# A change to a kernel

A Trainium2 kernel in raw Bass. Each change is traced through the code before it is run; then its result is given, and at the end why.

## The inputs

From the reference program:

~~~python
D_MODEL = 1024
BATCH = 1
SEQ = 512
DEPTH = 2
HEAD_DIM = 64
ROT_DIM = HEAD_DIM // 4
ROPE_THETA = 500000.0
NORM_EPS = 1e-6
Q_BLOCK = 128
NEG_INF = -1e30
FORCED = 1e9
NSA_HEADS = 4
NSA_CMP_LEN = 32
NSA_CMP_STRIDE = 16
NSA_CMP_HIDDEN = 256
NSA_SLC_LEN = 64
NSA_TOPK = 16
NSA_WINDOW = 512
NSA_W = NSA_HEADS * HEAD_DIM
S5_GROUPS = 16
S5_GROUP_CH = 16
S5_W = S5_GROUPS * S5_GROUP_CH
S5_STATE = 64
GDN_HEADS = 4
GDN_CONV = 4
GDN_CHUNK = 64
GDN_W = GDN_HEADS * HEAD_DIM
SB_HEADS = 4
SB_W = SB_HEADS * HEAD_DIM
N_BRANCH = 4
BRANCH_W = NSA_W
D_FF = 256 * math.ceil(8 * D_MODEL / (3 * 256))
IN_SPLITS = (NSA_W, 6 * HEAD_DIM, 3 * NSA_HEADS, S5_W, 3 * GDN_W, GDN_HEADS, GDN_HEADS, GDN_W, 3 * SB_W, N_BRANCH * D_MODEL)
D_IN = sum(IN_SPLITS)
IN_OFFSETS = tuple(int(v) for v in np.cumsum(IN_SPLITS)[:-1])
kernel_name = "hybrid_nsa_s5_gdn_stickbreaking_block"
~~~

The reference program's inputs, by name, type and shape:

~~~text
x: float32 [1, 512, 1024]
positions: int32 [1, 512]
attn_norm: float32 [2, 1024]
w_in: float32 [2, 1024, 6804]
nsa_q_norm: float32 [2, 64]
nsa_k_norm: float32 [2, 3, 64]
nsa_cmp_pos: float32 [2, 2, 32, 64]
nsa_cmp_k_w1: float32 [2, 2048, 256]
nsa_cmp_k_w2: float32 [2, 256, 64]
nsa_cmp_v_w1: float32 [2, 2048, 256]
nsa_cmp_v_w2: float32 [2, 256, 64]
s5_lam_re: float32 [2, 16, 64]
s5_lam_im: float32 [2, 16, 64]
s5_log_dt: float32 [2, 16]
s5_b_re: float32 [2, 16, 64, 16]
s5_b_im: float32 [2, 16, 64, 16]
s5_c_re: float32 [2, 16, 16, 64]
s5_c_im: float32 [2, 16, 16, 64]
s5_d: float32 [2, 256]
s5_glu_w: float32 [2, 256, 512]
gdn_conv_w: float32 [2, 4, 768]
gdn_a_log: float32 [2, 4]
gdn_dt_bias: float32 [2, 4]
gdn_o_norm: float32 [2, 64]
w_branch: float32 [2, 4, 256, 1024]
w_out: float32 [2, 1024, 1024]
ffn_norm: float32 [2, 1024]
w_gate: float32 [2, 1024, 2816]
w_up: float32 [2, 1024, 2816]
w_down: float32 [2, 2816, 1024]
~~~

## The kernel

This version passes the check below. Parts that the changes do not touch are left out, as marked.

~~~python
from contextlib import ExitStack
import concourse.bass as bass
import numpy as np
from concourse import mybir
ALU = mybir.AluOpType
ACT = mybir.ActivationFunctionType
AX_X = mybir.AxisListType.X
F32 = mybir.dt.float32
I32 = mybir.dt.int32
BF16 = mybir.dt.bfloat16
F32R = mybir.dt.float32r
P = 128
D = 1024
KT = D // P
S = 512
# ... lines 16 to 46 left out
FILL = {"blocks": [1] * 8, "hidden": 1, "gelu": 1, "gsum": 2, "qk": 1, "grow": 1, "turn": 1, "skq": 1,
        "level": [0] * 6, "chunk": [1] * NT, "oss": 1, "s5": [1] * 8, "glu": 2,
        "sb": [1, 1, 1, 1, 1], "norms": 1, "rot": 2, "nsa": [0, 1, 1, 1, 1, 1, 0, 1]}
BEFORE_GELU = sum(FILL["blocks"]) + FILL["hidden"]
BEFORE_GROW = BEFORE_GELU + FILL["gelu"] + FILL["gsum"] + FILL["qk"]
BEFORE_SKK = BEFORE_GROW + FILL["grow"] + FILL["turn"]
BEFORE_S5 = BEFORE_SKK + FILL["skq"] + sum(FILL["level"]) + sum(FILL["chunk"]) + FILL["oss"]
GLU_AT = BEFORE_S5 + sum(FILL["s5"]) + FILL["glu"]
BEFORE_NSA = GLU_AT + sum(FILL["sb"])
assert BEFORE_NSA + FILL["norms"] + FILL["rot"] + sum(FILL["nsa"]) == len(FILLERS)
SLAB = {}
RAW = [f"ck{i}" for i in range(4)] + [f"cv{i}" for i in range(4)] + ["cw2", "glu"]
def _slabs():
    names = ["small"] + [n for n, _ in FIRST]
    at = [sum(FILL["blocks"][:i + 1]) for i in range(8)] + [BEFORE_GELU + FILL["gelu"], GLU_AT]
# ... lines 62 to 83 left out
def _const_columns():
    at = 0
    for name, n in [("ident", P), ("ones", P), ("blk", P), ("le", P), ("ge", P), ("lt", P), ("negq", P),
                    ("negk", P), ("gt", P), ("lev", 7 * P), ("rot", P), ("freq", 1), ("cneg", NT * NCMP),
# ... lines 88 to 97 left out
ORD = [sum(n not in RAW for n in NAMES[:i]) for i in range(NSLAB + 1)]
# ... lines 99 to 108 left out
def program(nc, a_x, a_pos, a_const, a_pack, a_w, a_gates, a_out):
    with ExitStack() as ctx:
# ... lines 111 to 115 left out
        PS = [ctx.enter_context(nc.psum_tensor(f"bank{i}", [P, 512], F32)) for i in range(8)]
# ... lines 117 to 163 left out
        ident, ones, blk = cst("ident"), cst("ones"), cst("blk")
        lev = cst("lev").rearrange("p (l c) -> p l c", l=7)
# ... lines 166 to 169 left out
        with nc.Block() as block:
# ... lines 171 to 177 left out
            def _(v):
# ... lines 179 to 185 left out
                step(v.tensor_copy(k, cosT[:, :].bitcast(I32)))
                step(v.tensor_scalar(ang, k, cst("freq"), None, ALU.mult))
                step(v.tensor_scalar(r, ang, INV_2PI, ROUND, ALU.mult, ALU.add))
                step(v.tensor_scalar(k, r, ROUND, None, ALU.subtract))
                for c in (C1, C2, C3):
                    step(v.scalar_tensor_tensor(ang, k, -c, ang, ALU.mult, ALU.add))
                step(v.tensor_scalar(ang, ang, -3.1415925, 3.1415925, ALU.max, ALU.min))
                step(v.scalar_tensor_tensor(k, ang, -1.0, ang, ALU.mult, ALU.max))
                step(v.tensor_copy(negm16[:, :], cst("negq")))
                step(v.tensor_copy(id16[:, :], ident))
            @block.scalar
            def _(a):
                a.wait_ge(s_rope, 9)
                a.activation(sinT[:, :], arena[:, 0:512], ACT.Sin).then_inc(s_rope_sin, 1)
                a.activation(cosT[:, :], arena[:, 512:1024], ACT.Sin, bias=TWO_PI / 4, scale=-1.0).then_inc(s_rope_sin, 1)
        slab_loaded = [sem(f"slab_loaded{i}") for i in range(RING)]
        slab_taken = [sem(f"slab_taken{i}") for i in range(RING)]
        gate_stored = [sem(f"gate_stored{i}") for i in range(2)]
        gate_back = [sem(f"gate_back{i}") for i in range(4)]
        q = {n: sem(n) for n in """
            pack_loaded slab_done proj_taken dve_step act_step
            bpad_ready bt_ps bt_taken abc_done sm_ps sm_ready trig_done
            sq_ready ss_ps rstd_ready h_tmp h_high h_ready
            w_high sbv_half
            blocks_ready cmp_nat cmp_nat_ready cmp_hid cmp1_ps  kc_ready
# ... lines 211 to 218 stand in the diff
            gy_ready s5_done
            sbz_ps z_copied nb_ready sp_exp sp_ln sp_ready sp_masked cum_ps d_ready d_masked wexp_ready sbpv_ps sb_done
            qn_ready rot_ps t_sin t_cos rot_ready kdup_ready vt_ps vt_ready
            sc_cmp_ps cmp_arg cmp_exp pc_ready pct_ps pct_ready
            sc_ps nm_ready p_ready pt_ps pt_ready pv_ps onat_ready ot_ps nsa_done
            gate_tanh br_ps br_taken merged_part merged_sum merged_high merged_ready o_high o_low
            xo_ready
            fg_tanh ga_ready hid_tmp hid_high hid_ready dn_taken""".split()}
        pjt = {n: pj[:, TI[n], :] for n in KEPT}
        t2k, t2v = comp[:, 0, :], comp[:, 1, :]
        bk = comp[:, 2, 0:496].rearrange("p (b n) -> p b n", b=16)
        bv = comp[:, 3, 0:496].rearrange("p (b n) -> p b n", b=16)
        def scol(at, n):
            return small[:, at:at + n]
        sm_all = scol(0, 80).rearrange("p (t c) -> p t c", c=20)
        e_sig = scol(80, 64).rearrange("p (t c) -> p t c", c=16)
        sig = scol(144, 64).rearrange("p (t c) -> p t c", c=16)
        xa, na, ea, g16, gc, gl, egc, egl, kdc, bg, la = (scol(208 + 16 * i, 16) for i in range(11))
        s5c = [scol(384 + 8 * i, 8) for i in range(24)]
        def unit(tt, h):
            return (tt // 2) * 8 + (h % 2) * 4 + (tt % 2) * 2 + h // 2
        UNITS = [(tt, h) for b in range(4) for tt in (2 * (b // 2), 2 * (b // 2) + 1) for h in (b % 2, b % 2 + 2)]
        mats = [arena[:, 2048 * i:2048 * (i + 1)].rearrange("p (u c) -> p u c", u=16) for i in range(4)]
        mL, mU, mT, mY = mats
        cv = arena[:, 8192:11264].rearrange("p (t s) -> p t s", t=6)
# ... lines 244 to 257 left out
        def half(h):
            return slice(HD * (h % 2), HD * (h % 2) + HD)
# ... lines 260 to 263 left out
        mL_flat, mU_flat, mT_flat, mY_flat = (arena[:, 2048 * i:2048 * (i + 1)] for i in range(4))
# ... lines 265 to 268 left out
        sqk = mT_flat.rearrange("p (t s) -> p t s", t=4)
# ... lines 270 to 302 left out
        PTN = [sum(m // 2 + 1 for m in range(k)) for k in range(2 * NT + 1)]
# ... lines 304 to 307 left out
        with nc.Fori(0, DEPTH) as layer:
            with nc.Block() as block:
# ... lines 310 to 322 left out
                def _(pe):
                    mm = nc.tensor.matmul
# ... lines 325 to 341 left out
                    def mm3(out, a, b, start, stop):
                        mm(out, a[0], b[0], start=start, stop=False)
                        mm(out, a[0], b[1], start=False, stop=False)
                        return mm(out, a[1], b[0], start=False, stop=stop)
# ... lines 346 to 348 left out
                    ALLP = slice(None)
                    turn = [0]
                    def stream_bank():
                        n = turn[0]
                        turn[0] += 1
# ... lines 354 to 362 left out
                    def values():
                        wv = [[x.rearrange("p k c -> p (k c)").rearrange("p (k c) -> p k c", k=4) for x in slab(n)]
                              for n in ("sbv0", "sbv1")]
                        for tp in range(2):
                            b = stream_bank()
                            for t in range(2):
                                for k in range(KT):
                                    c = slice(P * (2 * tp + t), P * (2 * tp + t) + P)
# ... lines 371 to 378 left out
                    def fill(n):
                        for _ in range(n):
                            name = FILLERS[filled[0]]
                            values() if name == "sbv" else column_tile(name)
                            filled[0] += 1
                    for k in range(KT):
                        pe.wait_ge(q["sq_ready"], k + 1)
                        last = mm(PS[6][:, :], ones, hs[:, k, :], start=(k == 0), stop=(k == KT - 1))
# ... lines 387 to 399 left out
                    for i, (name, _) in enumerate(FIRST):
                        if i:
                            column_tile(name)
                        if i == 1:
                            pe.wait_ge(q["proj_taken"], 1)
                            for t in range(NT):
                                last = nc.tensor.transpose(PS[7][:, 20 * t:20 * t + 20], smT[0:20, P * t:P * t + P],
                                                           ident[0:20, 0:20])
                            last.then_inc(q["sm_ps"], 1)
                    for kv, blocks in enumerate((bk, bv)):
                        for j in range(4):
                            fill(FILL["blocks"][4 * kv + j])
# ... lines 412 to 416 left out
                            for i in range(4 * j, 4 * j + 4):
                                last = mm(PS[6 + kv][0:NCMP, 0:256], blocks[:, i, :], w[:, i % 4, :],
                                          start=(i == 0), stop=(i == 15))
                            raw_used(last, name)
                    fill(FILL["hidden"])
                    pe.wait_ge(q["cmp_nat_ready"], 2)
                    for c in range(4):
                        last = nc.tensor.transpose(PS[5][:, 31 * c:31 * c + 31], cmpT[0:NCMP, P * c:P * c + P],
                                                   ident[0:NCMP, 0:NCMP])
                    last.then_inc(q["cmp_nat"], 1)
                    fill(FILL["gelu"])
                    w = raw_slab("cw2")
                    pe.wait_ge(q["cmp_hid"], 1)
                    for hc in range(2):
                        mm(PS[7][:, 128:159], w[:, P * hc:P * hc + P], cmp_h[:, hc, :], start=(hc == 0), stop=(hc == 1))
                    for hc in range(2):
                        last = mm(PS[7][0:31, 192:256], cmp_h[:, 2 + hc, :], w[:, 256 + HD * hc:256 + HD * hc + HD],
# ... lines 434 to 436 left out
                    mm(PS[7][:, 320:351], blk, kc_s, start=True, stop=True).then_inc(q["head_ss"], 1)
                    def turn_inputs(c):
# ... lines 439 to 443 left out
                        for r in range(2):
                            for t in range(2):
                                last = nc.tensor.transpose(PS[7][:, (2 * r + t) * P:(2 * r + t + 1) * P],
                                                           bpad[:, c, r, 4 * t:4 * t + 4, :].rearrange("p i s -> p (i s)"),
                                                           ident)
                        last.then_inc(q["bt_ps"], 1)
                    fill(FILL["gsum"])
                    pe.wait_ge(q["g_ready"], 1)
                    mm(PS[2][:, 0:16], cst("le"), g16, start=True, stop=True)
                    mm(PS[2][:, 16:32], ones, g16, start=True, stop=True).then_inc(q["gsum_ps"], 1)
                    for i in range(4):
# ... lines 455 to 457 left out
                        mm(PS[3 + i][:, :], blk, mT_flat[:, S * i:S * i + S], start=True, stop=True).then_inc(q["qkss_ps"], 1)
                    fill(FILL["qk"])
                    turn_inputs(0)
                    for b in range(4):
                        pe.wait_ge(q["qk_rstd"], b + 1)
                        for j, (tt, h) in enumerate(UNITS[4 * b:4 * b + 4]):
                            last = mm(PS[3 + b][:, P * j:P * j + P], g16[:, 4 * tt + h:4 * tt + h + 1].broadcast_to([P, P]),
                                      cst("le"), start=True, stop=True)
                        last.then_inc(q["grow_ps"], 1)
                    fill(FILL["grow"])
                    turn_inputs(1)
                    pe.wait_ge(q["qk_ready"], 4)
                    for b in range(4):
                        pe.wait_ge(q["grow_exp"], b + 1)
                        for t in range(2):
                            for i in range(2):
                                tt = 2 * (b % 2) + t
                                last = nc.tensor.transpose(PS[3 + b][:, 256 * t + P * i:256 * t + P * i + P],
                                                           cv[:, 2 + 2 * (b // 2) + i, P * tt:P * tt + P], ident)
                        last.then_inc(q["tr_ps"], 1)
                    fill(FILL["turn"])
                    turn_inputs(2)
                    for other, done in ((2, "skk_ps"), (0, "skq_ps")):
                        for b in range(4):
                            if other == 2:
                                pe.wait_ge(q["tr_taken"], [1, 2, 3, 4][b])
                            else:
                                pe.wait_ge(q["l_part"], b + 1)
                            for j, (tt, h) in enumerate(UNITS[4 * b:4 * b + 4]):
                                last = mm(PS[3 + b][:, P * j:P * j + P], cv[half(h), 2 + h // 2, P * tt:P * tt + P],
                                          cv[half(h), other + h // 2, P * tt:P * tt + P], start=True, stop=True)
                            last.then_inc(q[done], 1)
                    fill(FILL["skq"])
                    turn_inputs(3)
                    for b in range(4):
                        pe.wait_ge(q["at_part"], b + 1)
# ... lines 494 to 545 stand in the diff
                        bank = PS[2 + tt]
                        for h in range(H):
                            last = mm(bank[half(h), P * (h // 2):P * (h // 2) + P], kbg[:, tt, HD * h:HD * h + HD],
                                      mU[:, unit(tt, h), :], start=True, stop=True)
                        last.then_inc(q["wt_ps"], 1)
                    pe.wait_ge(q["wt_ready"], NT)
                    for tt in range(NT):
                        if tt:
                            pe.wait_ge(q["st_ready"], 4 * tt + 1)
                            pe.wait_ge(q["vn_ready"], 2 * tt)
                            pe.wait_ge(q["o_taken"], 2 * tt)
                        else:
                            pe.wait_ge(q["st_ready"], 1)
                        for h in range(H):
                            out = PS[2 + h % 2][:, HD * (h // 2):HD * (h // 2) + HD]
                            mm(out, mU[:, unit(tt, h), :], vb[:, tt, HD * h:HD * h + HD], start=True, stop=False)
                            last = mm(out, wt[half(h), tt, h // 2, :], state[half(h), h // 2, :], start=False, stop=True)
                        last.then_inc(q["vn_ps"], 1)
                        if tt == 0:
                            pe.wait_ge(q["qd_ready"], 8)
                        pe.wait_ge(q["vn_ready"], 2 * tt + 2)
                        for h in range(H):
                            out = PS[6 + h % 2][half(h), P * (h // 2):P * (h // 2) + P]
                            mm(out, state[half(h), h // 2, :], qd[half(h), h // 2, P * tt:P * tt + P], start=True, stop=False)
                            last = mm(out, vn[:, h, :], aT[:, unit(tt, h), :], start=False, stop=True)
                        last.then_inc(q["o_ps"], 1)
                        for h in range(H):
                            out = PS[4 + h % 2][half(h), HD * (h // 2):HD * (h // 2) + HD]
                            last = mm(out, kdec[:, tt, HD * h:HD * h + HD], vn[:, h, :], start=True, stop=True)
                        last.then_inc(q["su_ps"], 1)
                        fill(FILL["chunk"][tt])
                    for i in range(2):
                        pe.wait_ge(q["head_sq"], 1 + i + 1)
                        mm(PS[2 + i][:, :], blk, o_sq[:, i, :], start=True, stop=True).then_inc(q["head_ss"], 1)
                    fill(FILL["oss"])
# ... lines 581 to 583 left out
                    def s5_inputs(i):
# ... lines 585 to 587 left out
                        for r in range(2):
                            for c in range(NT):
                                last = mm(PS[2 + 2 * (i % 2) + r][:, P * c:P * c + P], bt[j:j + 32, c, r, i // 4, :],
                                          pj[j:j + 32, TI["u0"] + i // 4, P * c:P * c + P], start=True, stop=True)
                        last.then_inc(q["bu_ps"], 1)
                    def s5_outputs(k):
                        pe.wait_ge(q["x_ready"], 2 * k + 2)
                        for c in range(NT):
                            out = PS[6 + k // 4][32 * (k % 4):32 * (k % 4) + 32, P * c:P * c + P]
                            for r, (name, m) in enumerate((("cre", 0), ("cim", 2))):
                                w = crot[:, r, c - 1, 32 * k:32 * k + 32] if c else prm(name)[:, 32 * k:32 * k + 32]
                                last = mm(out, w, s5_m(k, m)[:, P * c:P * c + P], start=(r == 0), stop=(r == 1))
                        last.then_inc(q["y5_ps"], 1)
                    s5_inputs(0)
                    for i in range(8):
                        if i < 7:
                            s5_inputs(i + 1)
                        fill(FILL["s5"][i])
# ... lines 606 to 610 left out
                    fill(FILL["glu"])
                    pe.wait_ge(q["gy_ready"], 2)
                    w = raw_slab("glu").rearrange("p (k c) -> p k c", k=2)
                    for m in range(4):
                        for k in range(2):
                            last = mm(PS[4 + m][:, :], w[:, k, P * m:P * m + P], gy[:, k, :], start=(k == 0), stop=(k == 1))
                    raw_used(last, "glu")
                    def sb_scores(n):
# ... lines 619 to 622 left out
                        mm(PS[2 + n % 2][:, 0:S - P * kb], pjt[f"sb{2 + i}"][half(h), P * kb:P * kb + P],
                           pjt[f"sb{i}"][half(h), P * kb:S], start=True, stop=True).then_inc(q["sbz_ps"], 1)
                    def sb_sums(n):
# ... lines 626 to 630 left out
                        for j in range(kb, NT):
                            last = mm(out[:, P * (j - kb):S - P * kb], cst("ge") if j == kb else ones,
                                      sb_sp(h, j)[:, P * j:S], start=(j == kb), stop=(j == NT - 1), skip_group_check=True)
                        last.then_inc(q["cum_ps"], 1)
                    def sb_values(h):
# ... lines 636 to 638 left out
                        for kb in range(NT):
                            last = mm(PS[6 + h % 2][half(h), P * kb:S], sbv[:, kb, HD * h:HD * h + HD],
                                      sb_z(h, kb)[:, P * kb:S], start=(kb == 0), stop=(kb == NT - 1), skip_group_check=True)
                        last.then_inc(q["sbpv_ps"], 1)
                    for h in range(H + 1):
# ... lines 644 to 651 left out
                        fill(FILL["sb"][h])
                        if h:
                            sb_values(h - 1)
                    for i in range(3):
                        pe.wait_ge(q["head_sq"], 3 + i + 1)
                        mm(PS[2 + i][:, :], blk, nsq[:, i, :], start=True, stop=True).then_inc(q["head_ss"], 1)
                    for t in range(NT):
                        last = nc.tensor.transpose(PS[5][:, P * t:P * t + P], pjt["vsvw"][:, P * t:P * t + P], ident)
                    last.then_inc(q["vt_ps"], 1)
                    fill(FILL["norms"])
                    for i in range(3):
                        pe.wait_ge(q["qn_ready"], i + 1)
                        mm(PS[2 + i][:, :], cst("rot"), nqn[:, i, :], start=True, stop=True).then_inc(q["rot_ps"], 1)
                    for par in range(2):
                        for tt in range(NT):
                            for i in range(2):
                                c = NCMP * (2 * tt + i)
                                last = mm(PS[6 + par][:, c:c + NCMP], nqn[HD * par:HD * par + HD, i, P * tt:P * tt + P],
                                          kcT[HD * par:HD * par + HD, :], start=True, stop=True)
                        last.then_inc(q["sc_cmp_ps"], 1)
                    fill(FILL["rot"])
# ... lines 673 to 677 left out
                    def nsa_transpose(m):
                        qt = m // 2
                        pe.wait_ge(q["p_ready"], 4 * m + 4)
                        for kb in range(qt + 1):
# ... lines 682 to 684 left out
                            for h in range(H):
                                last = nc.tensor.transpose(PS[4 + x % 2][:, P * h:P * h + P], nP[m % 2][:, h, P * kb:P * kb + P], ident)
                            last.then_inc(q["pt_ps"], 1)
                    def nsa_scores(m, heads):
                        qt, br = m // 2, m % 2
                        wid = P * (qt + 1)
                        for h in heads:
# ... lines 692 to 695 left out
                            mm(out[:, 0:wid], nqr[half(h), h // 2, P * qt:P * qt + P], kdup[half(h), br, 0:wid],
                               start=True, stop=False, skip_group_check=True)
                            mm(out[:, wid - P:wid], id16[:, :], negm16[:, :], start=False, stop=True,
                               skip_group_check=True).then_inc(q["sc_ps"], 1)
                    def nsa_output(qt):
                        pe.wait_ge(q["onat_ready"], qt + 1)
                        for i in range(2):
                            last = nc.tensor.transpose(PS[6][:, P * i:P * i + P], nO[:, P * i:P * i + P], ident)
                        last.then_inc(q["ot_ps"], 1)
                    nsa_scores(0, range(H))
                    for m in range(2 * NT):
# ... lines 707 to 712 left out
                        if br == 0:
                            if qt:
                                nsa_output(qt - 1)
                            for h in range(H):
                                u = 8 * (h % 2) + 2 * qt + h // 2
                                last = nc.tensor.transpose(PS[7][0:NCMP, P * h:P * h + P], npc[:, u, :], ident)
                            last.then_inc(q["pct_ps"], 1)
                        fill(FILL["nsa"][m])
                        if br == 0:
# ... lines 722 to 724 left out
                            for h in range(H):
                                last = mm(PS[6][:, 256 + HD * h:256 + HD * h + HD], npct[0:NCMP, P * h:P * h + P],
                                          vc[0:NCMP, :], start=True, stop=True)
                        pe.wait_ge(q["pt_ready"], PTN[m] + qt + 1)
                        for h in range(H):
                            for kb in range(qt + 1):
                                last = mm(PS[6 + br][:, HD * h:HD * h + HD], npt[:, kb, P * h:P * h + P],
# ... lines 732 to 757 left out
                    for k in range(KT):
                        pe.wait_ge(q["sq_ready"], KT + k + 1)
                        last = mm(PS[2][:, :], ones, hs2[:, k, :], start=(k == 0), stop=(k == KT - 1))
# ... lines 761 to 794 left out
                def _(a):
# ... lines 796 to 801 left out
                    turn = [0]
                    def stream(name):
                        n = turn[0]
                        turn[0] += 1
# ... lines 806 to 808 left out
                    def high_to(end):
                        while split[0] < end:
# ... lines 811 to 817 left out
                            act(wH[:, ORD[i] % SPLIT], raw[:, i % RING], ACT.Copy).then_inc(q["w_high"], 1)
                    def evacuate(out, name, scale=1.0):
                        act(out, stream(name)[:, :], ACT.Copy, scale=scale).then_inc(q["proj_taken"], 1)
                        high_to(ahead(SLAB[name]))
                    filled = [0]
                    def fill(n):
                        for _ in range(n):
                            name = FILLERS[filled[0]]
                            filled[0] += 1
                            if name == "sbv":
                                for tp in range(2):
                                    if tp == 0:
                                        a.wait_ge(q["sbv_half"], 1)
                                        b = PS[turn[0] % 2]
                                        turn[0] += 1
                                    else:
                                        b = stream("sbv1")
                                    act(sbv[:, 2 * tp:2 * tp + 2, :], b[:, :].rearrange("p (t c) -> p t c", t=2), ACT.Copy)\
                                        .then_inc(q["proj_taken"], 1)
                                high_to(ahead(SLAB["sbv1"]))
                            elif name in TI:
                                evacuate(pjt[name], name, 0.125 if name in ("sb0", "sb1") else 1.0)
                            else:
                                g = int(name[4:])
                                if g >= 2:
                                    a.wait_ge(gate_stored[g % 2], 16 * (g // 2))
                                evacuate(gst[:, g % 2, :], name)
                                a.wait_ge(q["proj_taken"], turn[0])
                                a.dma_start(a_gates[g // 4, :, g % 4, :], gst[:, g % 2, :]).then_inc(gate_stored[g % 2], 16)
# ... lines 847 to 861 left out
                    for k in range(KT):
                        a.wait_ge(q["h_tmp"], k + 1)
                        act(hH[:, k, :], hs[:, k, :], ACT.Copy).then_inc(q["h_high"], 1)
# ... lines 865 to 871 left out
                    act(smT[0:20, :], stream("small")[0:20, :], ACT.Copy).then_inc(q["proj_taken"], 1)
                    high_to(ahead(SLAB["small"]))
                    for i, (name, _) in enumerate(FIRST):
                        if name == "kcvc":
                            b = stream(name)
                            act(t2k[0:HD, :], b[0:HD, :], ACT.Copy)
                            act(t2k[HD:P, 0:S - 1], b[0:HD, 1:S], ACT.Copy)
                            act(t2v[0:HD, :], b[HD:P, :], ACT.Copy)
                            act(t2v[HD:P, 0:S - 1], b[HD:P, 1:S], ACT.Copy).then_inc(q["proj_taken"], 1)
# ... lines 881 to 883 left out
                        if i == 1:
                            a.wait_ge(q["sm_ps"], 1)
                            act(small[:, 0:80], PS[7][:, 0:80], ACT.Copy).then_inc(q["sm_ready"], 1)
# ... lines 887 to 897 left out
                    for j in range(8):
                        fill(FILL["blocks"][j])
# ... lines 900 to 907 left out
                    for kv in range(2):
                        a.wait_ge(q["slab_done"], SLAB[f"c{'kv'[kv]}3"] + 1)
                        act(cmpT[0:NCMP, 256 * kv:256 * kv + 256], PS[6 + kv][0:NCMP, 0:256], ACT.Copy)\
                            .then_inc(q["cmp_nat_ready"], 1)
                    high_to(ahead(SLAB["cv3"]))
                    fill(FILL["hidden"])
                    a.wait_ge(q["cmp_nat"], 1)
                    act(cx, PS[5][:, 0:124], ACT.Copy).then_inc(q["cmp1_ps"], 1)
                    a.wait_ge(q["cmp_arg"], 1)
                    act(ct, ct, ACT.Tanh, scale=GELU_C).then_inc(q["cmp_exp"], 1)
                    fill(FILL["gelu"])
                    a.wait_ge(q["slab_done"], SLAB["cw2"] + 1)
                    step(act(kcT, PS[7][:, 128:159], ACT.Copy))
                    act(vc[0:NCMP, :], PS[7][0:NCMP, 192:256], ACT.Copy)
                    act(kc_s, kcT, ACT.Square).then_inc(q["head_sq"], 1)
                    a.wait_ge(q["head_ss"], 1)
                    rsqrt(kc_r, PS[7][:, 320:351], HD, q["head_rstd"])
                    high_to(ahead(SLAB["cw2"]))
                    fill(FILL["gsum"])
                    for i in range(4):
                        a.wait_ge(q["qkss_ps"], i + 1)
                        last = act(rqk[:, i, :], PS[3 + i][:, :], ACT.Ln, bias=EPS)
                    step(last)
                    for i in range(4):
                        act(rqk[:, i, :], rqk[:, i, :], ACT.Exp, scale=-0.5).then_inc(q["qk_rstd"], 1)
                    fill(FILL["qk"])
                    a.wait_ge(q["gsum_taken"], 1)
                    act(egc, gc, ACT.Exp)
                    act(egl, gl, ACT.Exp)
                    act(kdc, kdc, ACT.Exp).then_inc(q["gexp_ready"], 1)
                    for b in range(4):
                        a.wait_ge(q["args_ready"], b + 1)
                        act(mT_flat[:, S * b:S * b + S], PS[3 + b][:, :], ACT.Exp).then_inc(q["grow_exp"], 1)
# ... lines 941 to 947 stand in the diff
                            .then_inc(q["wt_ready"], 1)
                    for tt in range(NT):
                        a.wait_ge(q["o_ps"], tt + 1)
                        for par in range(2):
                            act(o_raw[HD * par:HD * par + HD, :, P * tt:P * tt + P],
                                PS[6 + par][HD * par:HD * par + HD, 0:256].rearrange("p (i c) -> p i c", i=2), ACT.Copy)\
                                .then_inc(q["o_taken"], 1)
                        fill(FILL["chunk"][tt])
                    a.wait_ge(q["o_taken"], 8)
                    for i in range(2):
                        act(o_sq[:, i, :], o_raw[:, i, :], ACT.Square).then_inc(q["head_sq"], 1)
                    for i in range(2):
                        act(z_th[:, i, :], pjt[f"z{i}"], ACT.Tanh, scale=0.5).then_inc(q["z_tanh"], 1)
                    rsqrts(o_rs, 2, HD, 1)
                    fill(FILL["oss"])
                    a.wait_ge(q["tab_ready"], 1)
                    act(s5_sin, s5_sin, ACT.Sin, scale=SIN_SCALE).then_inc(q["sin_ready"], 1)
                    act(s5_cos, s5_cos, ACT.Sin, scale=-SIN_SCALE, bias=TWO_PI / 4).then_inc(q["sin_ready"], 1)
                    for i in range(8):
                        fill(FILL["s5"][i])
                    for i in range(2):
                        a.wait_ge(q["y5_ready"], i + 1)
                        act(y5b[:, i, :], y5a[:, i, :], ACT.Square).then_inc(q["y5_sq"], 1)
                    for i in range(2):
                        a.wait_ge(q["y5_ready"], 2 + i + 1)
                        act(y5b[:, i, :], y5b[:, i, :], ACT.Tanh, scale=GELU_C).then_inc(q["y5_tanh"], 1)
                    fill(FILL["glu"])
# ... lines 975 to 980 left out
                    for h in range(H + 1):
                        now = range(4 * h, 4 * h + 4) if h < H else ()
                        for n in now:
# ... lines 984 to 987 left out
                            act(z, PS[2 + n % 2][:, 0:S - P * (3 - n % 4)], ACT.Copy).then_inc(q["z_copied"], 1)
# ... lines 989 to 1003 left out
                        fill(FILL["sb"][h])
# ... lines 1005 to 1009 left out
                    act(nvt[:, :, :], PS[5][:, :].rearrange("p (t c) -> p t c", t=4), ACT.Copy).then_inc(q["vt_ready"], 1)
                    fill(FILL["norms"])
                    a.wait_ge(q["rot_ready"], 4)
                    act(kdup[HD:P, 0, :], kdup[0:HD, 0, :], ACT.Copy).then_inc(q["kdup_ready"], 1)
                    act(kdup[0:HD, 1, :], kdup[HD:P, 1, :], ACT.Copy).then_inc(q["kdup_ready"], 1)
                    a.wait_ge(q["cmp_arg"], 2)
                    act(npc_flat, npc_flat, ACT.Exp).then_inc(q["cmp_exp"], 1)
                    fill(FILL["rot"])
# ... lines 1018 to 1026 left out
                    def nsa_store(qt):
                        a.wait_ge(q["ot_ps"], qt + 1)
                        act(nsa_out[:, :, P * qt:P * qt + P], PS[6][:, 0:256].rearrange("p (i c) -> p i c", i=2),
                            ACT.Copy).then_inc(q["nsa_done"], 1)
                    nsa_exps(0, range(H))
                    for m in range(2 * NT):
# ... lines 1033 to 1038 left out
                        fill(FILL["nsa"][m])
# ... lines 1040 to 1045 left out
                    for j in range(8):
                        act(oH[:, j, :], mixed[j // 2][:, j % 2, :], ACT.Copy).then_inc(q["o_high"], 1)
                    for dt in range(KT):
                        a.wait_ge(gate_back[dt % 4], 16 * (dt // 4 + 1))
                        act(gload[:, dt % 4], gload[:, dt % 4], ACT.Tanh, scale=0.5).then_inc(q["gate_tanh"], 1)
                        if dt:
                            a.wait_ge(q["merged_sum"], dt)
                            act(mH[:, dt - 1, :], mtmp[:, (dt - 1) % 2, 0, :], ACT.Copy).then_inc(q["merged_high"], 1)
# ... lines 1054 to 1058 left out
                    act(mH[:, KT - 1, :], mtmp[:, (KT - 1) % 2, 0, :], ACT.Copy).then_inc(q["merged_high"], 1)
# ... lines 1060 to 1065 left out
                    for k in range(KT):
                        a.wait_ge(q["h_tmp"], KT + k + 1)
                        act(hH[:, k, :], hs2[:, k, :], ACT.Copy).then_inc(q["h_high"], 1)
                    for f in range(FT):
# ... lines 1070 to 1075 left out
                        act(hidH[:, f, :], fh[:, f % 2, :], ACT.Copy).then_inc(q["hid_high"], 1)
# ... lines 1077 to 1079 left out
                def _(v):
                    chain = [0]
                    tt_, ts, stt = nc.vector.tensor_tensor, nc.vector.tensor_scalar, nc.vector.scalar_tensor_tensor
                    M, A_, SU = ALU.mult, ALU.add, ALU.subtract
# ... lines 1084 to 1088 left out
                    def low_to(end):
                        while split[0] < end:
# ... lines 1091 to 1093 left out
                            tt_(wL[:, ORD[i] % SPLIT], raw[:, i % RING], wH[:, ORD[i] % SPLIT].bitcast(F32), SU)\
                                .then_inc(slab_taken[i % RING], 1)
                    def low(out, x, high):
                        return tt_(out, x, high.bitcast(F32), SU)
# ... lines 1098 to 1112 left out
                    step(ts(tmp1, tmp1, ROUND, None, SU))
# ... lines 1114 to 1119 left out
                    step(ts(uh, uh, ROUND12, None, SU))
# ... lines 1121 to 1134 left out
                    step(ts(abr, abr, 1.0, None, SU))
# ... lines 1136 to 1141 left out
                    step(tt_(fim, tmp1, tmp2, SU))
                    step(tt_(fim, fim, den, M))
                    def turns(stage, f, g, tmp, t, hi, lo):
                        if stage == 0:
                            step(tt_(tmp, t, hi, M))
                        elif stage == 1:
                            step(ts(g, tmp, ROUND, None, A_))
                            step(ts(g, g, ROUND, None, SU))
                        elif stage == 2:
                            step(tt_(f, tmp, g, SU))
# ... lines 1152 to 1154 left out
                        elif stage == 4:
                            step(ts(g, f, ROUND, None, A_))
                            step(ts(g, g, ROUND, None, SU))
                        elif stage == 5:
                            step(tt_(f, f, g, SU))
# ... lines 1160 to 1191 left out
                    def rotate(out_re, out_im, re, im, done=None):
# ... lines 1193 to 1202 left out
                        return tt_(out_im, r1, r2, SU)
# ... lines 1204 to 1213 left out
                    for pad, x, y, op in ((bpad[:, 0, 0], br, bi, SU), (bpad[:, 0, 1], bi, br, A_)):
                        step(tt_(b1, x, freb, M))
                        step(tt_(b2, y, fimb, M))
                        for s in range(2):
                            r, c = slice(HD * s, HD * s + HD), slice(16 * s, 16 * s + 16)
# ... lines 1219 to 1233 left out
                    tt_(kdc, gl, gc, SU).then_inc(q["gsum_taken"], 1)
# ... lines 1235 to 1246 left out
                    for b in range(4):
                        v.wait_ge(q["grow_ps"], b + 1)
                        for j, (tt, h) in enumerate(UNITS[4 * b:4 * b + 4]):
                            c = gc[:, 4 * tt + h:4 * tt + h + 1]
                            ps = PS[3 + b][:, P * j:P * j + P]
                            ts(mL[:, 4 * b + j, :], ps, c, 0.0, SU, ALU.max)
                            last = ts(mY[:, 4 * b + j, :], ps, c, 0.0, SU, ALU.min)
# ... lines 1254 to 1263 left out
                        tt = 2 * (b % 2)
                        ps = PS[3 + b][:, :].rearrange("p (t h e) -> p t h e", t=2, h=4)
                        if b < 2:
                            tt_(kbg[:, tt:tt + 2, :].rearrange("p t (h e) -> p t h e", h=4), ps, per_token(b4[0], tt), M)
                            tt_(kdec[:, tt:tt + 2, :].rearrange("p t (h e) -> p t h e", h=4), ps, per_token(b4[1], tt), M)\
                                .then_inc(q["tr_taken"], 1)
                        else:
                            tt_(vb[:, tt:tt + 2, :].rearrange("p t (h e) -> p t h e", h=4), ps, per_token(b4[2], tt), M)\
                                .then_inc(q["tr_taken"], 1)
                    take_inputs(2)
                    for b in range(4):
                        r = slice(S * b, S * b + S)
                        v.wait_ge(q["skk_ps"], b + 1)
                        v.wait_ge(q["dmask_ready"], 3 * b + 3)
                        tt_(mL_flat[:, r], PS[3 + b][:, :], mL_flat[:, r], M).then_inc(q["l_part"], 1)
                    v.wait_ge(q["skq_ps"], 4)
                    v.wait_ge(q["qd_ready"], 8)
                    for b in range(4):
                        r = slice(S * b, S * b + S)
                        tt_(aT_flat[:, r], PS[3 + b][:, :], mY_flat[:, r], M).then_inc(q["at_part"], 1)
                    take_inputs(3)
                    def four(x):
                        return x.unsqueeze(1).broadcast_to([P, 4, P])
                    def bank4(b):
                        return PS[b][:, :].rearrange("p (u c) -> p u c", u=4)
                    for b in range(4):
                        u = slice(4 * b, 4 * b + 4)
                        v.wait_ge(q["y0_ps"], b + 1)
# ... lines 1292 to 1323 stand in the diff
                        v.wait_ge(q["vn_ps"], tt + 1)
                        for par in range(2):
                            nc.vector.tensor_copy(vn[:, par::2, :], PS[2 + par][:, 0:P].rearrange("p (i e) -> p i e", i=2))\
                                .then_inc(q["vn_ready"], 1)
                        v.wait_ge(q["su_ps"], tt + 1)
                        for h in range(H):
                            x = state[half(h), h // 2, :]
                            stt(x, x, egl[half(h), 4 * tt + h:4 * tt + h + 1],
                                PS[4 + h % 2][half(h), HD * (h // 2):HD * (h // 2) + HD], M, A_).then_inc(q["st_ready"], 1)
                        for stage in ((0, 1), (2, 3), (4, 5), ())[tt]:
                            turns(stage, *s5_turns)
                    turns(6, *s5_turns).then_inc(q["tab_ready"], 1)
                    for i in range(2):
                        v.wait_ge(q["z_tanh"], i + 1)
                        v.wait_ge(q["head_rstd"], 1 + i + 1)
                        step(stt(z_th[:, i, :], z_th[:, i, :], 1.0, pjt[f"z{i}"], A_, M))
                        step(stt(o_raw[:, i, :], o_raw[:, i, :], prm("on"), o_rs[:, i, :], M, M))
                        stt(pjt[f"z{i}"], z_th[:, i, :], 0.5, o_raw[:, i, :], M, M).then_inc(q["gdn_done"], 1)
                    v.wait_ge(q["gdn_done"], 2)
                    def chunks(x):
                        return x.rearrange("p (c t) -> p c t", c=NT)
                    def s5_cs(i):
                        return (x[:, i, :].unsqueeze(1).broadcast_to([P, NT, P]) for x in (s5_cos, s5_sin))
                    def s5_turn_in(i):
                        c_, s_ = s5_cs(i)
# ... lines 1349 to 1388 left out
                    def sb_abs(n):
                        h, kb = n // 4, 3 - n % 4
                        r = slice(P * kb, S)
# ... lines 1392 to 1395 left out
                    def sb_softplus(n):
                        h, kb = n // 4, 3 - n % 4
                        r = slice(P * kb, S)
# ... lines 1399 to 1402 left out
                    def sb_softplus_mask(n):
                        h, kb = n // 4, 3 - n % 4
                        c = slice(P * kb, P * kb + P)
# ... lines 1406 to 1412 left out
                    def sb_weight_mask(n):
                        h, kb = n // 4, 3 - n % 4
                        c = slice(P * kb, P * kb + P)
# ... lines 1416 to 1449 left out
                    tt_(npc, npc, nc1.unsqueeze(2).broadcast_to([P, 16, NCMP]), SU).then_inc(q["cmp_arg"], 1)
# ... lines 1451 to 1553 left out
                def _(g):
                    tt_, M, A_, SU = nc.gpsimd.tensor_tensor, ALU.mult, ALU.add, ALU.subtract
                    split = [0]
                    def low_to(end):
                        while split[0] < end:
# ... lines 1559 to 1563 left out
                            tt_(wL[:, ORD[i] % SPLIT], raw[:, i % RING], wH[:, ORD[i] % SPLIT].bitcast(F32), SU)\
# ... lines 1565 to 1578 left out
                    for b in range(4):
                        u = slice(4 * b, 4 * b + 4)
                        g.wait_ge(q["dexp_ready"], 2 * b + 2)
                        tt_(mL[:, u, :], mL[:, u, :], cst("gt").unsqueeze(1).broadcast_to([P, 4, P]), M)\
                            .then_inc(q["dmask_ready"], 1)
                        tt_(mY[:, u, :], mY[:, u, :], cst("le").unsqueeze(1).broadcast_to([P, 4, P]), M)\
# ... lines 1585 to 1587 left out
                        for x in range(2):
                            be = sig[:, t0 + x, 12 + par:15 + par:2] if par == 0 else sig[:, t0 + x, 13:16:2]
                            last = tt_(mL[:, 4 * b + 2 * x:4 * b + 2 * x + 2, :], mL[:, 4 * b + 2 * x:4 * b + 2 * x + 2, :],
# ... lines 1591 to 1600 left out
                    for tt in range(NT):
                        for par in range(2):
                            r = slice(HD * par, HD * par + HD)
                            u = unit(tt, par)
                            if tt + par:
                                g.wait_ge(q["qd_ready"], 2 * tt + par)
                            tt_(qd[r, :, P * tt:P * tt + P], cv[r, 0:2, P * tt:P * tt + P], mT[r, u:u + 2, :], M)\
                                .then_inc(q["qd_ready"], 1)
                    g.wait_ge(q["qd_ready"], 8)
                    low_of(BEFORE_S5 + 2)
                    def s5_sums_in(i):
# ... lines 1612 to 1614 left out
                        tt_(m3, m3, m4, SU).then_inc(q["w_ready"], 1)
                    s5_sums_in(0)
                    for i in range(8):
                        if i < 7:
                            s5_sums_in(i + 1)
                        low_of(min(BEFORE_S5 + sum(FILL["s5"][:i + 1]) + 1, GLU_AT - 1))
                        m1, m2, m3, m4 = (s5_m(i, j) for j in range(4))
                        g.wait_ge(q["n_ready"], 4 * i + 2)
                        tt_(m1, m1, m2, SU).then_inc(q["x_ready"], 1)
# ... lines 1624 to 1626 left out
                    for i in range(3):
# ... lines 1628 to 1633 left out
                        else:
                            for x in range(2):
                                r = slice(HD * x, HD * x + HD)
# ... lines 1637 to 1656 left out
def _stream(i, l):
# ... lines 1658 to 1679 left out
    for dt in range(KT):
        c = slice(P * dt, P * dt + P)
# ... lines 1682 to 1723 left out
def _constants():
# ... lines 1725 to 1729 left out
    put("ident", r == c)
# ... lines 1731 to 1738 left out
    lev = np.zeros((P, 7, P))
    for n in range(7):
        s = 1 << n
        lev[:, n] = (r // (2 * s) == c // (2 * s)) & (r % (2 * s) < s) & (c % (2 * s) >= s)
    put("lev", lev)
# ... lines 1744 to 1780 left out
~~~

## The check

Each version is built for the chip and then run in the instruction-level simulator with its race detector on. The run must end, and the outputs must be finite and agree with the reference within bounds. A version can fail by a data race, a semaphore race, a deadlock, NaN or inf, wrong values, a read of memory that it has not written, or a refusal by the build. The simulator fills memory that was never written with NaN and refuses most reads of bytes that still belong to an earlier tile. The race detector takes semaphore waits and drains, with what follows from them, as order. Queue order serves between TensorE's matmuls and transposes, except in the row-tile case below; on another engine it does not order a compute instruction's write after an earlier compute instruction's read, whatever the distance. It also counts as data races, when nothing orders them, two engines on one PSUM bank and 32-partition quadrant, reads included; two matmuls from different row tiles of one tiling mode into one bank and quadrant; and two Pool instructions in which different Q7 cores both read or both write the same 16 partitions, the cores being counted from each operand's start partition. A wait on an engine's compute instruction covers its earlier compute instructions. Most reads of SBUF or PSUM bytes last written under another tensor's name are refused, padding included.

## Change 1, to the kernel above

~~~diff
--- before.py
+++ after.py
@@ -211,8 +211,8 @@
             sig_exp sig_ready xa_neg xa_ln g_ready gsum_ps gsum_taken gexp_ready
             conv_ready tanh_ready silu_ready sqk_ready qkss_ps qk_rstd qk_ready
             grow_ps args_ready grow_exp qd_ready tr_ps tr_taken dexp_ready dmask_ready
-            skk_ps l_part skq_ps at_part y0_ps u0_ready t0_ps t0_ready
-            y_ps y_ready du_ps u_ready dt_ps t_ready wt_ps wt_ready
+            skk_ps l_part skq_ps at_part y0_ps u0_ready
+            y_ps y_ready du_ps u_ready t_ps t_ready wt_ps wt_ready
             vn_ps vn_ready o_ps o_taken su_ps st_ready
             head_sq head_ss head_rstd z_tanh gdn_done
             tab_ready sin_ready bu_ps m_ready w_ready z_ready n_ready x_ready y5_ps y5_ready y5_sq y5_tanh
@@ -494,52 +494,51 @@
                         for j in range(4):
                             last = nc.tensor.transpose(PS[3 + b][:, P * j:P * j + P], mL[:, 4 * b + j, :], ident)
                         last.then_inc(q["y0_ps"], 1)
-                    for b in range(4):
-                        pe.wait_ge(q["u0_ready"], 2 * b + 2)
-                        for j in range(4):
-                            last = nc.tensor.transpose(PS[3 + b][:, P * j:P * j + P], mY[:, 4 * b + j, :], ident)
-                        last.then_inc(q["t0_ps"], 1)
                     def y_product(n):
                         b = n % 4
                         if n >= 4:
                             pe.wait_ge(q["u_ready"], n - 3)
                         else:
-                            pe.wait_ge(q["t0_ready"], 4)
+                            pe.wait_ge(q["u0_ready"], 2 * n + 2)
                         if n >= 2:
                             pe.wait_ge(q["y_ready"], n - 1)
                         for j in range(4):
                             last = mm(PS[2 + n % 2][:, P * j:P * j + P], mL[:, 4 * b + j, :], mU[:, 4 * b + j, :],
                                       start=True, stop=True)
                         last.then_inc(q["y_ps"], 1)
-                    def ut_product(n):
+                    def t_transpose(n):
+                        b = n % 4
+                        if n >= 2:
+                            pe.wait_ge(q["t_ready"], n - 1)
+                        for j in range(4):
+                            last = nc.tensor.transpose(PS[6 + n % 2][:, P * j:P * j + P], mU[:, 4 * b + j, :], ident)
+                        last.then_inc(q["t_ps"], 1)
+                    def u_product(n):
                         b = n % 4
                         pe.wait_ge(q["y_ready"], n + 1)
-                        if n >= 4:
-                            pe.wait_ge(q["t_ready"], n - 3)
+                        pe.wait_ge(q["t_ready"], n + 1)
                         if n >= 2:
                             pe.wait_ge(q["u_ready"], n - 1)
                         for j in range(4):
                             last = mm(PS[4 + n % 2][:, P * j:P * j + P], mT[:, 4 * b + j, :], mY[:, 4 * b + j, :],
                                       start=True, stop=True)
                         last.then_inc(q["du_ps"], 1)
-                        if n < 20:
-                            if n >= 2:
-                                pe.wait_ge(q["t_ready"], n - 1)
-                            for j in range(4):
-                                last = mm(PS[6 + n % 2][:, P * j:P * j + P], mY[:, 4 * b + j, :], mT[:, 4 * b + j, :],
-                                          start=True, stop=True)
-                            last.then_inc(q["dt_ps"], 1)
                     pe.wait_ge(q["kc_ready"], 1)
                     pe.wait_ge(q["bt_taken"], NT)
                     for lv in range(6):
-                        y_product(4 * lv)
-                        y_product(4 * lv + 1)
-                        ut_product(4 * lv)
-                        y_product(4 * lv + 2)
-                        ut_product(4 * lv + 1)
-                        y_product(4 * lv + 3)
-                        ut_product(4 * lv + 2)
-                        ut_product(4 * lv + 3)
+                        n = 4 * lv
+                        y_product(n)
+                        t_transpose(n)
+                        y_product(n + 1)
+                        t_transpose(n + 1)
+                        u_product(n)
+                        y_product(n + 2)
+                        t_transpose(n + 2)
+                        u_product(n + 1)
+                        y_product(n + 3)
+                        t_transpose(n + 3)
+                        u_product(n + 2)
+                        u_product(n + 3)
                         fill(FILL["level"][lv])
                     pe.wait_ge(q["u_ready"], 24)
                     for tt in range(NT):
@@ -941,7 +940,13 @@
                         act(mL_flat[:, S * b:S * b + S], mL_flat[:, S * b:S * b + S], ACT.Exp, scale=-1.0)\
                             .then_inc(q["dexp_ready"], 1)
                         act(mY_flat[:, S * b:S * b + S], mY_flat[:, S * b:S * b + S], ACT.Exp).then_inc(q["dexp_ready"], 1)
-                    fill(FILL["grow"] + FILL["turn"] + FILL["skq"] + sum(FILL["level"]))
+                    fill(FILL["grow"] + FILL["turn"] + FILL["skq"])
+                    a.wait_ge(q["qd_ready"], 8)
+                    for n in range(24):
+                        a.wait_ge(q["t_ps"], n + 1)
+                        act(mT_flat[:, S * (n % 4):S * (n % 4) + S], PS[6 + n % 2][:, :], ACT.Copy).then_inc(q["t_ready"], 1)
+                        if n % 4 == 3:
+                            fill(FILL["level"][n // 4])
                     for tt in range(NT):
                         a.wait_ge(q["wt_ps"], tt + 1)
                         act(wt[:, tt], PS[2 + tt][:, 0:256].rearrange("p (i c) -> p i c", i=2), ACT.Copy, scale=-1.0)\
@@ -1292,32 +1297,24 @@
                         tt_(mY[:, u, :], bank4(3 + b), four(lev[:, 0, :]), M).then_inc(q["u0_ready"], 1)
                         v.wait_ge(q["u0_ready"], 2 * b + 1)
                         tt_(mU[:, u, :], four(ident), mY[:, u, :], SU).then_inc(q["u0_ready"], 1)
-                    v.wait_ge(q["qd_ready"], 8)
-                    for b in range(4):
-                        u = slice(4 * b, 4 * b + 4)
-                        v.wait_ge(q["t0_ps"], b + 1)
-                        tt_(mT[:, u, :], four(ident), bank4(3 + b), SU).then_inc(q["t0_ready"], 1)
                     def y_mask(n):
                         b = n % 4
                         v.wait_ge(q["y_ps"], n + 1)
                         tt_(mY[:, 4 * b:4 * b + 4, :], bank4(2 + n % 2), four(lev[:, 1 + n // 4, :]), M)\
                             .then_inc(q["y_ready"], 1)
-                    def ut_update(n):
+                    def u_update(n):
                         u = slice(4 * (n % 4), 4 * (n % 4) + 4)
                         v.wait_ge(q["du_ps"], n + 1)
                         tt_(mU[:, u, :], mU[:, u, :], bank4(4 + n % 2), SU).then_inc(q["u_ready"], 1)
-                        if n < 20:
-                            v.wait_ge(q["dt_ps"], n + 1)
-                            tt_(mT[:, u, :], mT[:, u, :], bank4(6 + n % 2), SU).then_inc(q["t_ready"], 1)
                     for lv in range(6):
                         y_mask(4 * lv)
                         y_mask(4 * lv + 1)
-                        ut_update(4 * lv)
+                        u_update(4 * lv)
                         y_mask(4 * lv + 2)
-                        ut_update(4 * lv + 1)
+                        u_update(4 * lv + 1)
                         y_mask(4 * lv + 3)
-                        ut_update(4 * lv + 2)
-                        ut_update(4 * lv + 3)
+                        u_update(4 * lv + 2)
+                        u_update(4 * lv + 3)
                     s5_turns = [s5_sin, s5_cos, s5_tmp, cst("t").unsqueeze(1).broadcast_to([P, 8, P])]
                     s5_turns += [x.unsqueeze(2).broadcast_to([P, 8, P]) for x in (uh, ul)]
                     for tt in range(NT):
~~~

### Trace

1. Hunks, in the diff's order.
- Semaphores: `t0_ps`, `t0_ready`, `dt_ps` go; `t_ps` appears; `t_ready` stays with a new owner.
- PE: the four-bank transposition of `mY` into PS[3..6] (`t0_ps`) goes. `y_product(n)` for n < 4 waits `u0_ready` >= 2n+2 instead of `t0_ready` >= 4. `t_transpose(n)` writes PS[6 + n % 2] from `mU`. `u_product(n)` waits on `t_ready` n+1 and writes PS[4 + n % 2]. The `dt` product goes. The level loop is rearranged.
- ACT: the combined fill splits. 24 copies PS[6 + n % 2] -> `mT_flat` quarter n % 4, incrementing `t_ready`, after `qd_ready` >= 8.
- DVE: the `qd_ready` wait, the `t0` loop and the `mT` updates go; `u_update` keeps the U part only.

2. Algebra. `y_product` gives mL^T·U, masked by `lev[1 + n // 4]` into `mY`. `u_product` gives mT^T·mY, so mT must equal U^T of the same level. `t_transpose(n)` reads `mU` block n % 4, and the ACT copy places it unscaled in the same block: mT = U^T, hence the product is U·Y as before. Units agree: u = 4b..4b+3 is columns 512b..512b+511 of the flat view. Each transposition fills [128,128] fp32 at P*j, 2 KiB per bank for four. No value error here.

3. Does `t_transpose(n)` see a finished U? For n=0, `y_product(0)` just before it on PE waits `u0_ready` >= 2, which includes mU block 0 (increment 2). For n=1 the wait is 4, n=2 is 6, n=3 is 8. For n=4, `u_ready` >= 1; for n=23, `u_ready` >= 20, update 19, same block 3. These waits precede the transposition on the same sequencer, so the read of U is ordered.

4. Can `u_update(n)` overwrite `mU` while it is being transposed? It waits `du_ps` >= n+1; `u_product(n)` follows `t_transpose(n)` and `y_product(n)` on PE, and the Trainium skill's tensor page states that matmuls complete in program order. The DVE write is therefore after both reads.

5. `mT` as destination of ACT. Its earlier readers include the Pool's `qd` products, which read `mT[r, u:u + 2, :]`; `a.wait_ge(q["qd_ready"], 8)` closes those. For n >= 4, the prior reader is `u_product(n-4)`: at n=4, `t_ps` >= 5 comes from a transposition issued after `u_product(0)`, at the end of level 0. Same at n=23 against `u_product(19)`. The reader of the new `mT`, `u_product(n)`, waits `t_ready` >= n+1. Ordered.

6. `mY`. `y_mask(n)` for n=4 overwrites block 0, read by `u_product(0)`; it waits `y_ps` >= 5, from a PE instruction after that product. At n=0, block 0 of `mY` was read by the DVE itself for mU (`four(ident)` minus `mY`). Is a write after an own read ordered? `y_ps` >= 1 came after PE's wait `u0_ready` >= 2, so the semaphore chain covers it. For n=3, `y_product(3)` waits 8. Fine.

7. Banks in steady state. `t_transpose(2)` writes PS[6] after `t_ready` >= 1, the ACT read of n=0. `t_transpose(3)` writes PS[7] after `t_ready` >= 2. At n=23 the wait is 22, copy 21, same bank 7. `u_product(2)` writes PS[4] after `u_ready` >= 1, `y_product(2)` writes PS[2] after `y_ready` >= 1.

8. The first users of each bank need their own look, since `t0_ready` >= 4 used to stand before everything. The DVE loop over b reads `bank4(3 + b)`, i.e. PS[3], PS[4], PS[5], PS[6], into `mY`, with increments 1, 3, 5, 7 of `u0_ready`.
- `y_product(0)`: PS[2], not in that set.
- `y_product(1)`: PS[3], read by increment 1, wait is 4. Covered.
- `u_product(0)`: PS[4]; it waits `y_ready` >= 1, from `y_mask(0)`, issued on DVE after the whole u0 loop; a wait on an engine's compute instruction covers its earlier compute instructions. Covered.
- `u_product(1)`: PS[5], same way.
- `t_transpose(1)`: PS[7], last used by `turn_inputs`; `bt_taken` >= NT stands ahead.
- `t_transpose(0)`: PS[6]. `if n >= 2` gives it no wait at all. What precedes it on PE is `kc_ready` >= 1, `bt_taken` >= NT and `u0_ready` >= 2.

9. Does any of those three imply `u0_ready` >= 7? Increment 2 is the mU write of b=0; the DVE still has b=1, 2, 3 to do, and b=3 is `tt_(mY[:, u, :], bank4(3 + b), ...)` on PS[6]. `bt_taken` is gathered by `take_inputs(3)`, printed before the u0 loop. The increment of `kc_ready` is in left-out lines; the u0 loop and what follows up to the level masks are printed and contain none, so a DVE increment would lie earlier. PE's own transpositions for b=3 are earlier on its queue and give no information about their reader. In the passing code `t0_ready` >= 4 came after all u0 reads on DVE; with the `t0` block removed that cover went too.

10. Schedule by hand: PE finishes transposing mL into PS[3..6] (`y0_ps` 4). DVE handles b=0, `u0_ready` reaches 2. PE runs `y_product(0)` and at once writes transposed U into PS[6], all 128 partitions. DVE is meanwhile on b=1 or b=2, its read of PS[6] still ahead or in progress. No semaphore path joins that read to the write. It is an unordered read and write of the same bytes, and also two engines on one bank and quadrant; the PSUM page warns that the hardware does not arbitrate. If the write lands first, `mY` block 3 also takes wrong data.

11. Remaining places. ACT's 24 copies need `t_ps`, which PE gives without needing ACT beyond copy n-2; `u_product(n)` needs copy n, already fed. No cycle; `FILL["level"]` is all 0, and the split fill totals match. After the levels, PS[6] and PS[7] are written by the `o` products following `wt_ready` >= NT, ACT increments after copy 23. `wt` goes to PS[2..5] after `u_ready` >= 24. ACT reading PSUM and writing fp32 SBUF is legal. No printed reference to `t0_ready` or `dt_ps` remains.

12. Weighing: the single defect found is the missing wait before `t_transpose(0)` on PS[6], against the DVE read for b=3. It lacks order on every schedule, so the race detector should meet it in the first layer, ahead of any value comparison. Wrong values are a possible consequence but rank below. The forecast is a data race; the only escape would be an unseen `kc_ready` chain that follows the u0 loop, for which nothing printed speaks.

Verdict before the run: it fails with a data race (chance of passing: 4 in 100).

### Result

The version failed with a data race.

~~~text
PsumBankConflict: PSUM bank conflict (core 0): DVE READ(bank6) and the earlier PE WRITE(bank6) both use PSUM bank 6, partitions 0-31, and nothing orders them: the earlier instruction is PE instruction #811 and engine DVE is only synchronized with PE instructions through #803.
Prior Instruction I-1138 :  PE Matmult out=[dt.float32@bank6_set+384:[[512, 128], [1, 128]]] in=[dt.float32@const_49_set:[[2585, 128], [1, 128]], dt.float32@arena_67_set+2432:[[12288, 128], [1, 128]]] start_tensor_calc=True stop_tensor_calc=True is_transpose=True tile_size=(128, 128) tile_position=(0, 0)  update:S[t_ps]++1
Current Instruction I-6886 : DVE TensorTensor wait:S[y0_ps]>=4 out=[dt.float32@arena_67_set+7680:[[12288, 128], [1, 512]]] in=[dt.float32@bank6_set:[[512, 128], [1, 512]], dt.float32@const_49_set+1152:[[2585, 128], [0, 4], [1, 128]]] op=AluOpType.mult  update:S[u0_ready]++1
~~~

## Trying a fix

Steps 8 to 10 found it. PE #811 is the last transposition of `t_transpose(0)` (column 384, updating `t_ps`); the DVE multiply waiting `y0_ps` >= 4 is the b=3 read of bank 6. DVE's cover ends at #803, and PE lacks a wait on that read.

~~~diff
--- before.py
+++ after.py
@@ -509,4 +509,6 @@
                     def t_transpose(n):
                         b = n % 4
+                        if n == 0:
+                            pe.wait_ge(q["u0_ready"], 8)
                         if n >= 2:
                             pe.wait_ge(q["t_ready"], n - 1)
~~~

`u0_ready` reaches 7 with the b=3 read of PS[6] and 8 with its `mU` write, so a wait for 8 orders the first write to that bank. The DVE loop needs only the four `y0_ps` increments, already issued by PE, so no cycle arises. PS[7] is covered by `bt_taken`, later rounds by `t_ready`. The remaining risk is a left-out user of `mT` or bank 6 that the first message hid; it looks small. Chance of passing: 90 in 100.

The patched version passed the check.

The run confirms that the wait before `t_transpose(0)` orders the first write to PS[6]; the patched version was not run on a chip. It cures the fault. A count of 7 would do. After the wait for 8, the waits of 4, 6 and 8 in `y_product` are redundant. "needs only the four `y0_ps` increments" is false: `v.wait_ge(q["u0_ready"], 2 * b + 1)` stands there too, on the DVE's own increments.

## Why change 1 failed

The deciding rule is that two engines on one PSUM bank and 32-partition quadrant need an order between them, reads included. It is in the check and in the Trainium skill's PSUM page, which says the hardware does not arbitrate. Before the change, the wait `t0_ready` >= 4 stood behind all four u0 reads on the DVE. A chip would be exposed to a collision or to transposed U in `mY` block 3 (not run).

The trace in hindsight. The forecast was right. Steps 8 and 9 decided it. One side remark in step 11 is false: at n = 4, 8, 12, 16 and 20 `t_transpose(n)` follows `u_product(n - 1)` on PE, which waits `t_ready` >= n, so PE does need copy n-1 there. That copy is fed by `t_transpose(n - 1)`, which is earlier, so the conclusion that there is no cycle stands. Step 5 also misplaces its calls: `u_product(0)` is issued in the middle of level 0 and `t_transpose(4)` in level 1, so neither is at the end of level 0; the order it concludes holds. Step 9 leaned on left-out lines for the `kc_ready` increment and for the body of `take_inputs`. The message settles that doubt, since it finds nothing that orders the two accesses and has the PE write come before the DVE read, which no wait on that read would allow. Step 10's schedule is borne out to the same extent. The patched version passed, so the check found no second fault behind the first.

To carry over. When a change removes a stage whose wait stood ahead of a loop, list the first access to each PSUM bank in that loop and check that some wait, direct or through a chain of semaphores, still orders it after the bank's earlier users on other engines, especially where a guard such as `if n >= 2` skips the first trips.
